# A change to a kernel

A Trainium2 kernel in Tile. Each change is traced through the code before it is run; then its result is given, and at the end why.

## The inputs

From the reference program:

~~~python
D_MODEL = 1024
BATCH = 1
SEQ = 1024
DEPTH = 1
CHUNK = 64
D_MIX = D_MODEL
N_MIXERS = 4
GROUP_W = D_MIX // N_MIXERS
POOL_CH = GROUP_W
POOL_WINDOWS = (2, 4, 8, 16)
POOL_GROUPS = len(POOL_WINDOWS)
POOL_GROUP_CH = POOL_CH // POOL_GROUPS
SGU_CH = GROUP_W
SGU_HEADS = 4
SGU_HEAD_CH = SGU_CH // SGU_HEADS
SGU_BLOCK = 128
SCONV_CH = GROUP_W
SCONV_WIDTH = 3
SSD_INNER = GROUP_W
SSD_HEADDIM = 64
SSD_HEADS = SSD_INNER // SSD_HEADDIM
SSD_GROUPS = 2
SSD_STATE = 128
SSD_CONV = 4
SSD_CHUNK = CHUNK
SSD_BC = SSD_GROUPS * SSD_STATE
SSD_CONV_CH = SSD_INNER + 2 * SSD_BC
IN_COLS = POOL_CH + 2 * SGU_CH + 3 * SCONV_CH + 2 * SSD_INNER + 2 * SSD_BC + SSD_HEADS
D_FF = ((8 * D_MODEL + 3 * 256 - 1) // (3 * 256)) * 256
EPS = 1e-6
kernel_name = 'hybrid_parallel_head_group_streaming_encoder'
_first_inputs = setup_inputs
_narrow_inputs = setup_inputs
~~~

## The kernel

This version passes the check below. Parts that the changes do not touch are left out, as marked.

~~~python
from contextlib import ExitStack
import concourse.bass as bass
import concourse.tile as tile
from concourse import mybir
from concourse.masks import make_identity
from concourse._compat import with_exitstack
F32 = mybir.dt.float32
F32R = mybir.dt.float32r
I32 = mybir.dt.int32
AF = mybir.ActivationFunctionType
ALU = mybir.AluOpType
P = 128
S = 1024
D = 1024
NK = D // P
NB = S // P
HS = 512
DFF = 2816
NF = DFF // P
EPS = 1e-6
WK = 1040
NH = 4
C_GMIX, C_GFFN, C_GFIN = 0, 8, 16
C_PB, C_PS = 24, 26
C_SCW = 28
C_CW = 34
C_CB = 58
C_NG = 64
C_SGUB = 66
C_INV = 70
NPAR = C_INV + 32
R_LG, R_LB, R_DTB, R_ALOG, R_D = 0, 256, 512, 516, 520
NROW = 524
@with_exitstack
def encoder_kernel(ctx, tc, xT, w_t, w_z, w_vd, w_u, pool_w, sgu_wT, par, row, w_out, w_gate, w_up, w_down, gfin, out):
    nc = tc.nc
    V = nc.vector
    PSUM = bass.MemoryType.PSUM
    const = ctx.enter_context(tc.tile_pool(name="const", bufs=1))
    hl = ctx.enter_context(tc.tile_pool(name="hl", bufs=1))
    acts = ctx.enter_context(tc.tile_pool(name="acts", bufs=8))
    part = const.tile([P, NPAR], F32, name="part")
    nc.sync.dma_start(out=part, in_=par)
    ident = const.tile([P, P], F32, name="ident")
    make_identity(nc, ident)
    tri = const.tile([P, P], F32, name="tri")
    nc.gpsimd.memset(tri, 1.0)
    nc.gpsimd.affine_select(out=tri, in_=tri, compare_op=ALU.is_ge, fill=0.0, base=0,
                            pattern=[[1, P]], channel_multiplier=-1)
    ones = const.tile([P, P], F32, name="ones")
    nc.gpsimd.memset(ones, 1.0)
    warm = const.tile([P, 1], F32, name="warm")
    nc.scalar.activation(out=warm, in_=ones[:, 0:1], func=AF.Square)
    def pc(c):
        return part[:, c:c + 1]
    def rsqrt(pool, x, n, tag):
        y = pool.tile([P, n], F32, name=f"rs_y_{tag}", tag=f"rs_y{n}", bufs=2)
        t = pool.tile([P, n], F32, name=f"rs_t_{tag}", tag=f"rs_t{n}", bufs=2)
        yi, xi = y.bitcast(I32), x.bitcast(I32)
        V.tensor_scalar(out=yi, in0=xi, scalar1=1, scalar2=None, op0=ALU.arith_shift_right)
        V.tensor_scalar(out=yi, in0=yi, scalar1=-1.0, scalar2=float(0x5F3759DF), op0=ALU.mult, op1=ALU.add)
        for _ in range(3):
            V.tensor_tensor(out=t, in0=y, in1=y, op=ALU.mult)
            V.scalar_tensor_tensor(out=t, in0=t, scalar=-0.5, in1=x, op0=ALU.mult, op1=ALU.mult)
            V.scalar_tensor_tensor(out=y, in0=t, scalar=1.5, in1=y, op0=ALU.add, op1=ALU.mult)
        return y
    def mm3(ps, whi, wlo, xhi, xlo, start, stop, skip=False):
        nc.tensor.matmul(ps, whi, xhi, start=start, stop=False, skip_group_check=skip)
        nc.tensor.matmul(ps, whi, xlo, start=False, stop=False, skip_group_check=skip)
        nc.tensor.matmul(ps, wlo, xhi, start=False, stop=stop, skip_group_check=skip)
    def split(src, hi, lo, scale=None, eng=None):
        if scale is None:
            nc.scalar.copy(out=hi, in_=src)
            (eng or V).tensor_tensor(out=lo, in0=src, in1=hi.bitcast(F32), op=ALU.subtract)
        else:
            nc.scalar.mul(out=hi, in_=src, mul=scale)
            V.scalar_tensor_tensor(out=lo, in0=src, scalar=scale, in1=hi.bitcast(F32),
                                   op0=ALU.mult, op1=ALU.subtract)
    def hl_tiles(k, name):
        hi = hl.tile([P, S], F32R, name=f"{name}_hi{k}", tag=f"hi{k}")
        lo = hl.tile([P, S], F32R, name=f"{name}_lo{k}", tag=f"lo{k}")
        return hi, lo
    def inv_rms(pool, psp, tag, qs, name):
        n = qs[0].shape[1] // P
        ps = psp.tile([P, 512], F32, name=f"ps_ss_{name}", tag=tag)
        for b in range(n):
            for i, q in enumerate(qs):
                nc.tensor.matmul(ps[:, b:b + 1], q[:, b * P:(b + 1) * P], ones[:, 0:1],
                                 start=(i == 0), stop=(i == len(qs) - 1))
        ms = pool.tile([P, n], F32, name=f"ms_{name}", tag=f"ms{n}", bufs=2)
        V.tensor_scalar(out=ms, in0=ps[:, :n], scalar1=1.0 / D, scalar2=EPS, op0=ALU.mult, op1=ALU.add)
        return rsqrt(pool, ms, n, name)
    def rows_by_dma(pool, psp, tag, rn, n, out, name):
        pt = psp.tile([P, 512], F32, name=f"ps_rt_{name}", tag=tag)
        nc.tensor.transpose(pt[0:n, 0:P], rn, ident)
        t = pool.tile([n, P], F32, name=f"rt_{name}", tag=f"rt{n}")
        V.tensor_copy(out=t, in_=pt[0:n, 0:P])
        dr = tc.dram_tile([1, n * P], F32, name=f"rd_{name}")
        nc.sync.dma_start(out=dr.rearrange("o (b s) -> (o b) s", b=n), in_=t)
        nc.sync.dma_start(out=out, in_=dr.to_broadcast([P, n * P]))
    mix = [acts.tile([P, S], F32, name=f"mix{i}", tag="act") for i in range(8)]
    with ExitStack() as a:
        wk = a.enter_context(tc.tile_pool(name="wk", bufs=5))
        whl = a.enter_context(tc.tile_pool(name="whl", bufs=4))
        wraw = a.enter_context(tc.tile_pool(name="wraw", bufs=2))
        bt = a.enter_context(tc.tile_pool(name="bt", bufs=1))
        sb = a.enter_context(tc.tile_pool(name="sb", bufs=1))
        psm = a.enter_context(tc.tile_pool(name="psm", bufs=5, space=PSUM))
        pss = a.enter_context(tc.tile_pool(name="pss", bufs=3, space=PSUM))
        def load_w(src, n, name, cuts=None):
            raw = wraw.tile([P, WK], F32, name=f"wr_{name}", tag="wraw")[:, :n]
            nc.sync.dma_start(out=raw, in_=src)
            hi = whl.tile([P, WK], F32R, name=f"wh_{name}", tag="whi")[:, :n]
            lo = whl.tile([P, WK], F32R, name=f"wl_{name}", tag="wlo")[:, :n]
            for c in cuts or (slice(0, n),):
                split(raw[:, c], hi[:, c], lo[:, c])
            return hi, lo
        def nat_weights(src, n, name):
            return [load_w(src[:, j * 4:(j + 1) * 4, :], 4 * n, f"{name}{j}") for j in range(2)]
        rB = bt.tile([P, S], F32, name="rB")
        vnt = bt.tile([P, NB, 256], F32, name="vnt")
        yzt = bt.tile([P, NB, 256], F32, name="yzt")
        xh, xl = [], []
        qa = [rB, yzt[:, 0:4, :].rearrange("p b c -> p (b c)")]
        first_w = None
        for k in range(NK):
            x = mix[k]
# ... lines 128 to 135 left out
        for k in range(NK):
            x = mix[k]
            q = qa[k % 2] if k < 2 else wk.tile([P, WK], F32, name=f"sq{k}", tag="wk")[:, :S]
# ... lines 139 to 141 left out
        rowt = bt.tile([P, NROW], F32, name="rowt")
        nc.sync.dma_start(out=rowt, in_=row.to_broadcast([P, NROW]))
        wTs = bt.tile([P, NH, P], F32, name="wTs")
        nc.sync.dma_start(out=wTs, in_=sgu_wT)
        nc.gpsimd.memset(wTs[64:128, :, 0:64], 0.0)
        pw = bt.tile([P, 2, P], F32, name="pw")
# ... lines 148 to 151 left out
        def proj_T(i, w_=None):
            hi, lo = w_ or load_w(w_t[i], S, f"t{i}")
            ps = [psm.tile([P, HS], F32, name=f"pt{i}_{h}", tag="mm") for h in range(2)]
            for k in range(NK):
                ks = slice(k * P, (k + 1) * P)
                for w1, x1, first, last in ((hi, xh, True, False), (hi, xl, False, False), (lo, xh, False, True)):
                    for h in range(2):
                        nc.tensor.matmul(ps[h], w1[:, ks], x1[k][:, h * HS:(h + 1) * HS],
                                         start=(k == 0 and first), stop=(k == NK - 1 and last))
            return ps
        def evac(ps, out):
            for h in range(2):
                hs = slice(h * HS, (h + 1) * HS)
                V.tensor_tensor(out=out[:, hs], in0=ps[h], in1=rB[:, hs], op=ALU.mult)
        def causal_conv(pre, taps, c0, out):
            nc.scalar.mul(out=out, in_=pre[:, 0:S], mul=pc(c0))
            for t in range(1, taps):
                V.scalar_tensor_tensor(out=out, in0=pre[:, t:t + S], scalar=pc(c0 + t), in1=out,
                                       op0=ALU.mult, op1=ALU.add)
        def proj_N(ws, n, b, name):
            ps = psm.tile([P, HS], F32, name=f"pn_{name}{b}", tag="mm")
            bs = slice(b * P, (b + 1) * P)
            for k in range(NK):
                hi, lo = (w_[:, (k % 4) * n:(k % 4 + 1) * n] for w_ in ws[k // 4])
                mm3(ps[:, :n], xh[k][:, bs], xl[k][:, bs], hi, lo, k == 0, k == NK - 1)
            return ps
        xbc = []
        def ssd_input(i, ps=None):
            ps = ps or proj_T(i)
            pre = wk.tile([P, WK], F32, name=f"pre{i}", tag="wk")
            nc.gpsimd.memset(pre[:, 0:3], 0.0)
            evac(ps, pre[:, 3:3 + S])
            c = wk.tile([P, WK], F32, name=f"cv{i}", tag="wk")[:, :S]
            causal_conv(pre, 4, C_CW + 4 * i, c)
            o = mix[6 + i] if i < 2 else bt.tile([P, S], F32, name=f"xbc{i}")
            nc.scalar.activation(out=o, in_=c, func=AF.Silu, bias=pc(C_CB + i))
            xbc.append(o)
        dt = sb.tile([P, NB, NH], F32, name="dt")
        vn = [vnt[:, b, :] for b in range(NB)]
        mv = sb.tile([P, NB, 2], F32, name="mv")
        first = proj_T(0, first_w)
        pv = [proj_N(wv, 260, b, "v") for b in range(2)]
        rn = inv_rms(sb, pss, "sm", qa, "x")
        for b in range(NB):
# ... lines 196 to 201 left out
            st = sb.tile([P, 6], F32, name=f"st{b}", tag="st", bufs=2)
# ... lines 203 to 206 left out
        mvr = sb.tile([P, NB], F32, name="mvr")
        V.tensor_scalar(out=mvr, in0=mv[:, :, 1], scalar1=EPS, scalar2=None, op0=ALU.add)
# ... lines 209 to 215 left out
        def small(name):
            return sb.tile([P, NB * NH], F32, name=name)
        dtf = dt.rearrange("p b h -> p (b h)")
        e, z, z2, pl, delta, da = (small(n) for n in ("sp_e", "sp_z", "sp_z2", "sp_p", "delta", "da"))
        V.scalar_tensor_tensor(out=e, in0=dtf, scalar=-1.0, in1=dtf, op0=ALU.mult, op1=ALU.min)
        nc.scalar.activation(out=e, in_=e, func=AF.Exp)
        V.tensor_scalar(out=z, in0=e, scalar1=2.0, scalar2=None, op0=ALU.add)
        V.reciprocal(out=z, in_=z)
        V.tensor_tensor(out=z, in0=z, in1=e, op=ALU.mult)
        V.tensor_tensor(out=z2, in0=z, in1=z, op=ALU.mult)
        V.tensor_scalar(out=pl, in0=z2, scalar1=1.0 / 17, scalar2=None, op0=ALU.mult)
        for m in (15, 13, 11, 9, 7, 5, 3):
            V.scalar_tensor_tensor(out=pl, in0=pl, scalar=1.0 / m, in1=z2, op0=ALU.add, op1=ALU.mult)
        V.scalar_tensor_tensor(out=pl, in0=pl, scalar=1.0, in1=z, op0=ALU.add, op1=ALU.mult)
        V.tensor_scalar(out=e, in0=dtf, scalar1=0.0, scalar2=None, op0=ALU.max)
        V.scalar_tensor_tensor(out=delta, in0=pl, scalar=2.0, in1=e, op0=ALU.mult, op1=ALU.add)
        av = sb.tile([P, NH], F32, name="av")
        nc.scalar.activation(out=av, in_=rowt[:, R_ALOG:R_ALOG + 4], func=AF.Exp)
        V.scalar_tensor_tensor(out=da.rearrange("p (b h) -> p b h", h=NH),
                               in0=delta.rearrange("p (b h) -> p b h", h=NH), scalar=-1.0,
                               in1=av.unsqueeze(1).to_broadcast([P, NB, NH]), op0=ALU.mult, op1=ALU.mult)
        acs, ea, te, dec, dte = (small(n) for n in ("acs", "ea", "te", "dec", "dte"))
        last = sb.tile([P, P], F32, name="last")
        V.tensor_copy(out=last, in_=ident[:, P - 1:P].to_broadcast([P, P]))
        ps = pss.tile([P, 512], F32, name="ps_acs", tag="sm")
        nc.tensor.matmul(ps[:, 0:32], tri, da, start=True, stop=True)
        V.tensor_copy(out=acs, in_=ps[:, 0:32])
        ps2 = pss.tile([P, 512], F32, name="ps_end", tag="sm")
        nc.tensor.matmul(ps2[:, 0:32], last, acs, start=True, stop=True)
        nc.scalar.activation(out=dec, in_=ps2[:, 0:32], func=AF.Exp)
        V.tensor_tensor(out=te, in0=ps2[:, 0:32], in1=acs, op=ALU.subtract)
        nc.scalar.activation(out=te, in_=te, func=AF.Exp)
        nc.scalar.activation(out=ea, in_=acs, func=AF.Exp)
        V.tensor_tensor(out=dte, in0=delta, in1=te, op=ALU.mult)
        ps3 = pss.tile([P, 512], F32, name="ps_acsT", tag="sm")
        nc.tensor.transpose(ps3[0:32, 0:P], acs, ident)
        acsT = sb.tile([32, P], F32, name="acsT")
        V.tensor_copy(out=acsT, in_=ps3[0:32, 0:P])
# ... lines 254 to 263 left out
        ss = sb.tile([P, NB * 2], F32, name="ss")
        yz = [yzt[:, b, :] for b in range(NB)]
        def per_head(t, b):
            return t[:, b * NH:(b + 1) * NH].unsqueeze(2).to_broadcast([P, NH, 64])
        def heads(t):
            return t.rearrange("p (h c) -> p h c", h=NH)
        def ssd_block(b, prev):
            bs = slice(b * P, (b + 1) * P)
            E = sb.tile([P, NH, P], F32, name=f"E{b}", tag="E", bufs=2)
# ... lines 273 to 277 left out
            pt = pss.tile([P, 512], F32, name=f"pt_x{b}", tag="sm")
# ... lines 279 to 281 left out
            xb = sb.tile([P, 512], F32, name=f"xb{b}", tag="xb", bufs=2)
            nc.scalar.copy(out=xb, in_=pt)
            pg = pss.tile([P, 512], F32, name=f"pg{b}", tag="sm")
            for g in range(2):
                nc.tensor.matmul(pg[:, g * P:(g + 1) * P], bT[g][:, bs], cT[g][:, bs], start=True, stop=True)
            Gm = sb.tile([P, 2, P], F32, name=f"Gm{b}", tag="Gm", bufs=1)
# ... lines 288 to 291 left out
            xd = sb.tile([P, 256], F32, name=f"xd{b}", tag="xd", bufs=1)
            xe = sb.tile([P, 256], F32, name=f"xe{b}", tag="xe", bufs=1)
            V.tensor_tensor(out=heads(xd), in0=heads(xb[:, 0:256]), in1=per_head(delta, b), op=ALU.mult)
            V.tensor_tensor(out=heads(xe), in0=heads(xb[:, 0:256]), in1=per_head(dte, b), op=ALU.mult)
            py = pss.tile([P, 512], F32, name=f"py{b}", tag="sm")
# ... lines 297 to 307 left out
            if prev is not None:
                yo = sb.tile([P, 256], F32, name=f"yo{b}", tag="yo", bufs=1)
# ... lines 310 to 312 left out
            for g in range(2):
                jk = sb.tile([P, P], F32, name=f"jk{b}{g}", tag="jk", bufs=1)
                nc.scalar.activation(out=jk, in_=y[:, g * P:(g + 1) * P], func=AF.Square,
                                     accum_out=ss[:, 2 * b + g:2 * b + g + 1])
            if b < NB - 1:
                pst = pss.tile([P, 512], F32, name=f"pst{b}", tag="sm")
# ... lines 319 to 321 left out
                new = sb.tile([P, 256], F32, name=f"prev{b}", tag="prev", bufs=2)
# ... lines 323 to 329 left out
        def ssd_end():
            V.tensor_scalar(out=ss, in0=ss, scalar1=1.0 / P, scalar2=EPS, op0=ALU.mult, op1=ALU.add)
            rs = rsqrt(sb, ss, NB * 2, "y")
            for b0 in range(0, NB, 2):
                pt = pss.tile([P, 512], F32, name=f"pty{b0}", tag="sm")
# ... lines 335 to 344 left out
        def gating(wu, b0):
            pt = pss.tile([P, 512], F32, name=f"ptb{b0}", tag="sm")
            for b in (b0, b0 + 1):
                pm = pss.tile([P, 512], F32, name=f"pm{b}", tag="sm")
# ... lines 349 to 351 left out
                mb = sb.tile([P, 256], F32, name=f"mb{b}", tag="mb", bufs=2)
# ... lines 353 to 362 left out
        def pooling(t):
            ps = proj_T(6 + t)
            xp = wk.tile([P, WK], F32, name=f"pp{t}", tag="wk")
# ... lines 366 to 368 left out
            for n, w in enumerate((2, 4) if t == 0 else (2, 4, 8, 16)):
                nxt = wk.tile([P, WK], F32, name=f"ps{t}_{w}", tag="wk")
# ... lines 371 to 384 left out
            for h in range(2):
                pq = pss.tile([P, 512], F32, name=f"pq{t}{h}", tag="sm")
# ... lines 387 to 390 left out
        def conv_c(t):
            gate_c[t] = wk.tile([P, WK], F32, name=f"cc{t}", tag="wk")[:, :S]
            evac(proj_T(8 + 3 * t), gate_c[t])
        def conv_h(t):
            cc = gate_c[t]
            ch = wk.tile([P, WK], F32, name=f"ch{t}", tag="wk")
            nc.gpsimd.memset(ch[:, 0:2], 0.0)
            evac(proj_T(9 + 3 * t), ch[:, 2:2 + S])
            V.tensor_tensor(out=ch[:, 2:2 + S], in0=ch[:, 2:2 + S], in1=cc, op=ALU.mult)
            causal_conv(ch, 3, C_SCW + 3 * t, cc)
            nc.gpsimd.tensor_tensor(out=cc, in0=cc, in1=rB, op=ALU.mult)
        def conv_b(t):
            ps = proj_T(10 + 3 * t)
            for h in range(2):
                hs = slice(h * HS, (h + 1) * HS)
                V.tensor_tensor(out=mix[4 + t][:, hs], in0=ps[h], in1=gate_c[t][:, hs], op=ALU.mult)
        wu = nat_weights(w_u, 256, "u")
        fill = [lambda: (gating(wu, 0), gating(wu, 2)), lambda: (gating(wu, 4), gating(wu, 6)),
                lambda: pooling(0), lambda: pooling(1), lambda: conv_c(0), lambda: conv_h(0),
                lambda: conv_c(1), lambda: conv_h(1)]
# ... lines 411 to 417 left out
    ext = ctx.enter_context(tc.tile_pool(name="ext", bufs=1, reuse_waits="tile"))
    sml = ctx.enter_context(tc.tile_pool(name="sml", bufs=1, reuse_waits="tile"))
    fp = ctx.enter_context(tc.tile_pool(name="fp", bufs=8, space=PSUM, reuse_waits="tile"))
    def bank(name):
        return fp.tile([P, HS], F32, name=name, tag="b")
# ... lines 423 to 427 left out
    T = {}
    def t_tiles(i, j, name):
        if i < 3:
            pool = ext2 if i == 2 else ext
            hi = pool.tile([P, S], F32R, name=f"{name}h{j}", tag=f"eh{i}{j}")
            lo = pool.tile([P, S], F32R, name=f"{name}l{j}", tag=f"el{i}{j}")
            return hi, lo
        return hl_tiles((i - 3) * 2 + j, name)
    def t_set(i, name):
        ts = [t_tiles(i, j, name) for j in range(2)]
        return [tuple(t[:, (kt % 2) * HS:(kt % 2 + 1) * HS] for t in ts[kt // 2]) for kt in range(4)]
    def squares(pool, d, s0, n, qa):
        src = h1[d][:, s0:s0 + n]
        if d < 2:
            nc.scalar.activation(out=qa[d], in_=src, func=AF.Square)
        else:
            q = pool.tile([P, HS], F32, name=f"q_{s0}_{n}_{d}", tag="q", bufs=2)[:, :n]
            nc.scalar.activation(out=q, in_=src, func=AF.Square)
            (V if d % 2 else nc.gpsimd).tensor_tensor(out=qa[d % 2], in0=qa[d % 2], in1=q, op=ALU.add)
    def sums(pool, n, name, tag=None, bufs=1):
        return [pool.tile([P, HS], F32, name=f"qa_{name}{i}", tag=tag or f"qa{i}", bufs=bufs)[:, :n] for i in range(2)]
    h1, rB2 = [], []
    def normed(pool, k, th, name, tag, bufs):
        t = pool.tile([P, HS], F32, name=name, tag=tag, bufs=bufs)
        V.scalar_tensor_tensor(out=t, in0=h1[k][:, th * HS:(th + 1) * HS], scalar=pc(C_GFFN + k), in1=rB2[th],
                               op0=ALU.mult, op1=ALU.mult)
        return t
    def rms_rows(rn2, th):
        r_ = sml.tile([P, HS], F32, name=f"rB2_{th}")
        rows_by_dma(sml, fp, "b", rn2, 4, r_, f"h{th}")
        rB2.append(r_)
    with tc.tile_pool(name="ro", bufs=1, side="right", reuse_waits="tile") as ro:
        wo, qa = [], []
        for th in range(2):
            qa.append(sums(sml, HS, f"h{th}"))
            hs = slice(th * HS, (th + 1) * HS)
            for d in range(NK):
                if th == 0:
                    raw = ro.tile([P, S], F32, name=f"or{d}", tag="raw", bufs=2)
                    nc.sync.dma_start(out=raw, in_=w_out[d])
                    hi = ro.tile([P, S], F32R, name=f"oh{d}")
                    lo = ro.tile([P, S], F32R, name=f"ol{d}")
                    split(raw, hi, lo)
                    wo.append((hi, lo))
                    t = acts.tile([P, S], F32, name=f"h{d}", tag="act")
# ... lines 473 to 482 left out
                if th == 1 and d == 2:
                    rms_rows(rn2, 0)
                    T[1], T[2] = t_set(0, "t1"), t_set(1, "t2")
                    for i in (1, 2):
                        for j in range(4):
                            split(normed(sml, 4 * (i - 1) + j, 0, f"n{i}{j}", "q", 2), *T[i][j])
    NP = NF // 2
    ext2 = ctx.enter_context(tc.tile_pool(name="ext2", bufs=1, reuse_waits="tile"))
    rf = ctx.enter_context(tc.tile_pool(name="rf", bufs=1, reuse_waits="tile"))
    def raw_tile(src, name):
        t = rf.tile([P, HS], F32, name=name, tag="raw", bufs=8)
        if src is not None:
            nc.sync.dma_start(out=t, in_=src)
        return t
    def w_pair(src, name, eng=None, tag="w", bufs=5):
        hi = rf.tile([P, HS], F32R, name=f"{name}h", tag=f"{tag}h", bufs=bufs)
        lo = rf.tile([P, HS], F32R, name=f"{name}l", tag=f"{tag}l", bufs=bufs)
        split(src, hi, lo, eng=eng)
        return hi, lo
    def sg_tile(name):
        return rf.tile([P, HS], F32, name=name, tag="sg", bufs=5)
    def blocks(w, c):
        return [w[2 * c + i][:, j * HS:(j + 1) * HS] for i in range(2) for j in range(2)]
    def minus(eng, out, a_, b_):
        eng.tensor_tensor(out=out, in0=a_, in1=b_, op=ALU.subtract)
    def strassen(w, c, name, done):
        a11, a12, a21, a22 = (raw_tile(s, f"r{name}{c}_{i}") for i, s in enumerate(blocks(w, c)))
        A, B, C, E = (bank(f"p{name}{c}{n}") for n in "ABCE")
        G = nc.gpsimd
        def product(i, src, ps, first, eng=None):
            hi, lo = w_pair(src, f"w{name}{c}_{i}", eng)
            for kt in range(4):
                ks = slice(kt * P, (kt + 1) * P)
                mm3(ps, hi[:, ks], lo[:, ks], *T[i][kt], first and kt == 0, kt == 3, not first)
        product(1, a11, A, True)
        c11 = sg_tile(f"{name}{c}11")
        nc.scalar.copy(out=c11, in_=A)
        product(2, a12, B, True)
        V.tensor_tensor(out=c11, in0=c11, in1=B, op=ALU.add)
        done(0, c11)
        s1, s2 = raw_tile(None, f"s1{name}{c}"), raw_tile(None, f"s2{name}{c}")
        G.tensor_tensor(out=s1, in0=a21, in1=a22, op=ALU.add)
        minus(G, s2, s1, a11)
        minus(G, a21, a11, a21)
        minus(G, a12, a12, s2)
        product(4, a22, C, True)
        product(6, s2, A, False)
        c12 = sg_tile(f"{name}{c}12")
        nc.scalar.copy(out=c12, in_=A)
        product(5, s1, E, True)
        product(7, a21, A, False)
        u3 = sml.tile([P, HS], F32, name=f"u3{name}{c}", tag="q", bufs=2)
        nc.scalar.copy(out=u3, in_=A)
        c22, c21 = sg_tile(f"{name}{c}22"), sg_tile(f"{name}{c}21")
        V.tensor_tensor(out=c22, in0=u3, in1=E, op=ALU.add)
        done(3, c22)
        V.tensor_tensor(out=c21, in0=u3, in1=C, op=ALU.add)
        done(2, c21)
        product(3, a12, E, False)
        V.tensor_tensor(out=c12, in0=c12, in1=E, op=ALU.add)
        done(1, c12)
    def g_split(g):
        return [w_pair(t, f"g{t.name}", tag=f"g{i}", bufs=1) for i, t in enumerate(g)]
    def load_down(c):
        wd = {}
        for dh in range(2):
            for i in range(2):
                f = 2 * c + i
                wd[i, dh] = w_pair(raw_tile(w_down[f * P:(f + 1) * P, dh * HS:(dh + 1) * HS], f"rd{f}{dh}"), f"wd{f}{dh}")
        return wd
    def down(c, gs, wd, d, s0, n):
        ps = bank(f"pd{c}_{s0}_{d}")[:, :n]
        ds_ = slice((d % 4) * P, (d % 4 + 1) * P)
        o = s0 % HS
        for i in range(2):
            hi, lo = gs[2 * i + s0 // HS]
            wh, wl = wd[i, d // 4]
            mm3(ps, wh[:, ds_], wl[:, ds_], hi[:, o:o + n], lo[:, o:o + n], i == 0, i == 1)
        V.tensor_tensor(out=h1[d][:, s0:s0 + n], in0=ps, in1=h1[d][:, s0:s0 + n], op=ALU.add)
    w0 = {}
    for n, (w, i) in enumerate(((w_gate, 0), (w_up, 0), (w_gate, 1), (w_up, 1))):
        for j in range(2):
            m = 2 * n + j
            src = raw_tile(w[i][:, j * HS:(j + 1) * HS], f"r0{m}")
            w0[n, j] = w_pair(src, f"w0{m}", **({} if m < 5 else dict(tag=f"g{m - 5}", bufs=1)))
    g = [None] * 4
    def plain(n, th, ks):
        i, up = n // 2, n % 2
        ps = bank(f"p0{th}{n}")
        for q, k in enumerate(ks):
            hi, lo = w0[n, k // 4]
            cs = slice((k % 4) * P, (k % 4 + 1) * P)
            mm3(ps, hi[:, cs], lo[:, cs], *b_of[th][k // 4][k % 4], q == 0, q == 7)
        if not up:
            g[2 * i + th] = sg_tile(f"g0{i}{th}")
            nc.scalar.activation(out=g[2 * i + th], in_=ps, func=AF.Silu)
        else:
            t = g[2 * i + th]
            V.tensor_tensor(out=t, in0=t, in1=ps, op=ALU.mult)
    b_of = [[T[1], T[2]], None]
    plain(0, 0, range(8))
    rn2 = inv_rms(sml, fp, "b", qa[1], "h1")
# ... lines 585 to 588 left out
    T[3], T[5], T[6], T[4] = t_set(2, "t3"), t_set(3, "t5"), t_set(4, "t6"), t_set(5, "t4")
    b12s = t_set(6, "b12")
    t3f = []
    n12, n22 = [], []
    for j in range(4):
        n12.append(normed(rf, j, 1, f"n12{j}", "raw", 8))
        split(n12[j], *b12s[j])
        n22.append(normed(rf, 4 + j, 1, f"n22{j}", "raw", 8))
        split(n22[j], *T[3][j])
    for j in range(4):
        if j < 2:
            t = rf.tile([P, HS], F32, name=f"t7f{j}", tag=f"g3{'hl'[j]}")
        else:
            t = sml.tile([P, HS], F32, name=f"t7f{j}", tag=f"qa{j - 2}")
        minus(nc.gpsimd, t, n22[j], n12[j])
        t3f.append(t)
        n11 = normed(sml, j, 0, f"n11{j}", "q", 2)
        minus(nc.gpsimd, n11, n12[j], n11)
        split(n11, *T[5][j])
        minus(nc.gpsimd, n12[j], n22[j], n11)
        split(n12[j], *T[6][j])
        n21 = normed(sml, 4 + j, 0, f"n21{j}", "q", 2)
        minus(nc.gpsimd, n21, n21, n12[j])
        split(n21, *T[4][j])
    b_of[1] = [b12s, T[3]]
    for n in range(4):
        plain(n, 1, [0, 4, 1, 5, 2, 6, 3, 7])
    T[7] = t_set(6, "t7")
    for j in range(4):
        split(t3f[j], *T[7][j])
    gs = g_split(g)
    for c in range(1, NP):
        g = [None] * 4
        def gate_done(i, t):
            nc.scalar.activation(out=t, in_=t, func=AF.Silu)
            g[i] = t
        def up_done(i, t):
            nc.gpsimd.tensor_tensor(out=g[i], in0=g[i], in1=t, op=ALU.mult)
        strassen(w_gate, c, "g", gate_done)
        wd = load_down(c - 1)
        for dh in range(2):
            for th in range(2):
                for d in range(4):
                    down(c - 1, gs, wd, dh * 4 + d, th * HS, HS)
        strassen(w_up, c, "u", up_done)
        gs = g_split(g)
    c = NP - 1
    hn = []
    for b in range(NB):
        t = ext.tile([P, S], F32, name=f"hn{b}", tag=f"e{'hl'[b % 2]}{b // 4}{b // 2 % 2}")
# ... lines 639 to 644 left out
    gf = hl.tile([P, S], F32, name="gf", tag="hi4")
    nc.sync.dma_start(out=gf, in_=gfin.to_broadcast([P, S]))
    wd = load_down(c)
    ss = sml.tile([P, 2, NB], F32, name="ssf")
    ms = sml.tile([P, NB], F32, name="msf")
    def block(b):
        bs = slice(b % 4 * P, (b % 4 + 1) * P)
        for q in range(2):
            qs = slice(q * HS, (q + 1) * HS)
            ps = bank(f"pn{b}{q}")
            for i in range(2):
                hi, lo = gs[2 * i + b // 4]
                mm3(ps, hi[:, bs], lo[:, bs], *wd[i, q], i == 0, i == 1)
            V.tensor_tensor(out=hn[b][:, qs], in0=ps, in1=hn[b][:, qs], op=ALU.add)
            jk = sml.tile([P, HS], F32, name=f"jk{b}{q}", tag="q", bufs=2)
            nc.scalar.activation(out=jk, in_=hn[b][:, qs], func=AF.Square, accum_out=ss[:, q, b:b + 1])
    def norm(b0, n):
        bs = slice(b0, b0 + n)
        m = ms[:, bs]
        V.tensor_tensor(out=m, in0=ss[:, 0, bs], in1=ss[:, 1, bs], op=ALU.add)
        V.tensor_scalar(out=m, in0=m, scalar1=1.0 / D, scalar2=EPS, op0=ALU.mult, op1=ALU.add)
        r = rsqrt(sml, m, n, f"f{b0}")
        for b in range(b0, b0 + n):
            for q in range(2):
                t = hn[b][:, q * HS:(q + 1) * HS]
                (V if b == NB - 1 and q else nc.gpsimd).tensor_tensor(out=t, in0=t, in1=gf[:, q * HS:(q + 1) * HS],
                                                                      op=ALU.mult)
        for b in range(b0, b0 + n):
            if b == NB - 1:
                for q in range(2):
                    t = hn[b][:, q * HS:(q + 1) * HS]
                    if q:
                        V.tensor_scalar(out=t, in0=t, scalar1=r[:, b - b0:b - b0 + 1], scalar2=None, op0=ALU.mult)
                    else:
                        nc.scalar.mul(out=t, in_=t, mul=r[:, b - b0:b - b0 + 1])
                    nc.sync.dma_start(out=out[b * P:(b + 1) * P, q * HS:(q + 1) * HS], in_=t)
            else:
                nc.scalar.mul(out=hn[b], in_=hn[b], mul=r[:, b - b0:b - b0 + 1])
                nc.sync.dma_start(out=out[b * P:(b + 1) * P, :], in_=hn[b])
# ... lines 684 to 689 left out
def _layout(i):
# ... lines 691 to 693 left out
    def tiles(m, width):
        k, n = m.shape
        return f(m.reshape(k // P, P, n // width, width).transpose(2, 1, 0, 3))
    def cols(v, n):
        return f(v).reshape(n, P).T
# ... lines 699 to 701 left out
    w_t = np.concatenate([w[:, c_x], w[:, c_bc], w[:, c_pool], *conv], axis=1)
# ... lines 703 to 708 left out
    par = np.concatenate([
        cols(i["norm_mix_g"], 8), cols(i["norm_ffn_g"], 8), cols(i["final_norm_g"], 8),
        cols(i["pool_b"], 2), cols(i["pool_scale"], 2), sc, cw, cols(i["ssd_conv_b"], 6),
        cols(i["ssd_norm_g"], 2), f(i["sgu_b"])[0].T, inv[0], inv[1]], axis=1)
    row = np.concatenate([f(i[n]).reshape(1, -1) for n in
                          ("sgu_ln_g", "sgu_ln_b", "ssd_dt_bias", "ssd_a_log", "ssd_d")], axis=1)
    return {
        "xT": f(f(i["x"])[0].T),
        "w_t": tiles(w_t, P).reshape(14, P, S),
        "w_z": nat(w[:, c_z]),
# ... lines 719 to 724 left out
        "w_out": tiles(f(i["w_out"])[0], P).reshape(NK, P, S),
        "w_gate": tiles(f(i["w_gate"])[0], P).reshape(NF, P, S),
        "w_up": tiles(f(i["w_up"])[0], P).reshape(NF, P, S),
        "w_down": f(i["w_down"])[0],
        "gfin": f(i["final_norm_g"]).reshape(1, D),
    }
def kernel(**inputs):
    import numpy as np
    import concourse.bacc as bacc
    from concourse.bass_utils import run_bass_kernel_spmd
    nc = bacc.Bacc("TRN2", target_bir_lowering=False, num_devices=1, dynamic_dma_scratch_size=256)
    arrays, args = {}, []
    for name, a in _layout(inputs).items():
        arrays[f"in_{name}"] = a
        args.append(nc.dram_tensor(f"in_{name}", a.shape, mybir.dt.from_np(a.dtype), kind="ExternalInput").ap())
    args.append(nc.dram_tensor("out", (S, D), F32, kind="ExternalOutput").ap())
    with tile.TileContext(nc) as tc:
        encoder_kernel(tc, *args)
    r = run_bass_kernel_spmd(nc, [arrays], core_ids=[0])
    return r.results[0]["out"][None]
~~~

## The check

Each version is built for the chip and then run in the instruction-level simulator with its race detector on. The run must end, and the outputs must be finite and agree with the reference within bounds. A version can fail by a data race, a semaphore race, a deadlock, NaN or inf, wrong values, a read of memory that it has not written, or a refusal by the build. The simulator fills memory that was never written with NaN and refuses most reads of bytes that still belong to an earlier tile. Tile gives a tile its slot at its first write; tiles of one tag take their slots in the order in which the code first writes them, while other ready work may be reordered; a deadlock over slots is found when the kernel is built.

## Change 1, to the kernel above

~~~diff
--- before.py
+++ after.py
@@ -17,6 +17,7 @@
 HS = 512
 DFF = 2816
 NF = DFF // P
+NP = NF // 2 - 1
 EPS = 1e-6
 WK = 1040
 NH = 4
@@ -32,30 +33,24 @@
 R_LG, R_LB, R_DTB, R_ALOG, R_D = 0, 256, 512, 516, 520
 NROW = 524
 @with_exitstack
-def encoder_kernel(ctx, tc, xT, w_t, w_z, w_vd, w_u, pool_w, sgu_wT, par, row, w_out, w_gate, w_up, w_down, gfin, out):
+def encoder_kernel(ctx, tc, xT, w_t, w_z, w_vd, w_u, pool_w, sgu_wT, par, row, w_out, w_gate, w_up, w_dp, w_dl, gfin, out):
     nc = tc.nc
     V = nc.vector
     PSUM = bass.MemoryType.PSUM
     const = ctx.enter_context(tc.tile_pool(name="const", bufs=1))
     hl = ctx.enter_context(tc.tile_pool(name="hl", bufs=1))
     acts = ctx.enter_context(tc.tile_pool(name="acts", bufs=8))
-    part = const.tile([P, NPAR], F32, name="part")
-    nc.sync.dma_start(out=part, in_=par)
+    gffn = const.tile([P, NK], F32, name="gffn")
+    nc.sync.dma_start(out=gffn, in_=par[:, C_GFFN:C_GFFN + NK])
     ident = const.tile([P, P], F32, name="ident")
     make_identity(nc, ident)
-    tri = const.tile([P, P], F32, name="tri")
-    nc.gpsimd.memset(tri, 1.0)
-    nc.gpsimd.affine_select(out=tri, in_=tri, compare_op=ALU.is_ge, fill=0.0, base=0,
-                            pattern=[[1, P]], channel_multiplier=-1)
-    ones = const.tile([P, P], F32, name="ones")
+    ones = const.tile([P, 1], F32, name="ones")
     nc.gpsimd.memset(ones, 1.0)
     warm = const.tile([P, 1], F32, name="warm")
-    nc.scalar.activation(out=warm, in_=ones[:, 0:1], func=AF.Square)
-    def pc(c):
-        return part[:, c:c + 1]
+    nc.scalar.activation(out=warm, in_=ones, func=AF.Square)
     def rsqrt(pool, x, n, tag):
-        y = pool.tile([P, n], F32, name=f"rs_y_{tag}", tag=f"rs_y{n}", bufs=2)
-        t = pool.tile([P, n], F32, name=f"rs_t_{tag}", tag=f"rs_t{n}", bufs=2)
+        y = pool.tile([P, n], F32, name=f"rs_y_{tag}", tag="rs_y", bufs=2)
+        t = pool.tile([P, n], F32, name=f"rs_t_{tag}", tag="rs_t", bufs=2)
         yi, xi = y.bitcast(I32), x.bitcast(I32)
         V.tensor_scalar(out=yi, in0=xi, scalar1=1, scalar2=None, op0=ALU.arith_shift_right)
         V.tensor_scalar(out=yi, in0=yi, scalar1=-1.0, scalar2=float(0x5F3759DF), op0=ALU.mult, op1=ALU.add)
@@ -85,15 +80,15 @@
         ps = psp.tile([P, 512], F32, name=f"ps_ss_{name}", tag=tag)
         for b in range(n):
             for i, q in enumerate(qs):
-                nc.tensor.matmul(ps[:, b:b + 1], q[:, b * P:(b + 1) * P], ones[:, 0:1],
+                nc.tensor.matmul(ps[:, b:b + 1], q[:, b * P:(b + 1) * P], ones,
                                  start=(i == 0), stop=(i == len(qs) - 1))
-        ms = pool.tile([P, n], F32, name=f"ms_{name}", tag=f"ms{n}", bufs=2)
+        ms = pool.tile([P, n], F32, name=f"ms_{name}", tag="ms", bufs=2)
         V.tensor_scalar(out=ms, in0=ps[:, :n], scalar1=1.0 / D, scalar2=EPS, op0=ALU.mult, op1=ALU.add)
         return rsqrt(pool, ms, n, name)
-    def rows_by_dma(pool, psp, tag, rn, n, out, name):
+    def rows_by_dma(pool, psp, tag, rn, n, out, name, rt=None, bufs=1):
         pt = psp.tile([P, 512], F32, name=f"ps_rt_{name}", tag=tag)
         nc.tensor.transpose(pt[0:n, 0:P], rn, ident)
-        t = pool.tile([n, P], F32, name=f"rt_{name}", tag=f"rt{n}")
+        t = pool.tile([n, P], F32, name=f"rt_{name}", tag=rt or f"rt{n}", bufs=bufs)
         V.tensor_copy(out=t, in_=pt[0:n, 0:P])
         dr = tc.dram_tile([1, n * P], F32, name=f"rd_{name}")
         nc.sync.dma_start(out=dr.rearrange("o (b s) -> (o b) s", b=n), in_=t)
@@ -107,6 +102,10 @@
         sb = a.enter_context(tc.tile_pool(name="sb", bufs=1))
         psm = a.enter_context(tc.tile_pool(name="psm", bufs=5, space=PSUM))
         pss = a.enter_context(tc.tile_pool(name="pss", bufs=3, space=PSUM))
+        part = bt.tile([P, NPAR], F32, name="part")
+        nc.sync.dma_start(out=part, in_=par)
+        def pc(c):
+            return part[:, c:c + 1]
         def load_w(src, n, name, cuts=None):
             raw = wraw.tile([P, WK], F32, name=f"wr_{name}", tag="wraw")[:, :n]
             nc.sync.dma_start(out=raw, in_=src)
@@ -120,6 +119,10 @@
         rB = bt.tile([P, S], F32, name="rB")
         vnt = bt.tile([P, NB, 256], F32, name="vnt")
         yzt = bt.tile([P, NB, 256], F32, name="yzt")
+        tri = bt.tile([P, P], F32, name="tri")
+        nc.gpsimd.memset(tri, 1.0)
+        nc.gpsimd.affine_select(out=tri, in_=tri, compare_op=ALU.is_ge, fill=0.0, base=0,
+                                pattern=[[1, P]], channel_multiplier=-1)
         xh, xl = [], []
         qa = [rB, yzt[:, 0:4, :].rearrange("p b c -> p (b c)")]
         first_w = None
@@ -417,6 +420,7 @@
         conv_b(1)
     ext = ctx.enter_context(tc.tile_pool(name="ext", bufs=1, reuse_waits="tile"))
     sml = ctx.enter_context(tc.tile_pool(name="sml", bufs=1, reuse_waits="tile"))
+    NM = 6
     fp = ctx.enter_context(tc.tile_pool(name="fp", bufs=8, space=PSUM, reuse_waits="tile"))
     def bank(name):
         return fp.tile([P, HS], F32, name=name, tag="b")
@@ -441,25 +445,25 @@
         if d < 2:
             nc.scalar.activation(out=qa[d], in_=src, func=AF.Square)
         else:
-            q = pool.tile([P, HS], F32, name=f"q_{s0}_{n}_{d}", tag="q", bufs=2)[:, :n]
+            q = pool.tile([P, HS], F32, name=f"q_{s0}_{n}_{d}", tag="m", bufs=NM)[:, :n]
             nc.scalar.activation(out=q, in_=src, func=AF.Square)
             (V if d % 2 else nc.gpsimd).tensor_tensor(out=qa[d % 2], in0=qa[d % 2], in1=q, op=ALU.add)
-    def sums(pool, n, name, tag=None, bufs=1):
-        return [pool.tile([P, HS], F32, name=f"qa_{name}{i}", tag=tag or f"qa{i}", bufs=bufs)[:, :n] for i in range(2)]
+    def sums(name):
+        return [sml.tile([P, HS], F32, name=f"qa_{name}{i}", tag="m", bufs=NM) for i in range(2)]
     h1, rB2 = [], []
     def normed(pool, k, th, name, tag, bufs):
         t = pool.tile([P, HS], F32, name=name, tag=tag, bufs=bufs)
-        V.scalar_tensor_tensor(out=t, in0=h1[k][:, th * HS:(th + 1) * HS], scalar=pc(C_GFFN + k), in1=rB2[th],
+        V.scalar_tensor_tensor(out=t, in0=h1[k][:, th * HS:(th + 1) * HS], scalar=gffn[:, k:k + 1], in1=rB2[th],
                                op0=ALU.mult, op1=ALU.mult)
         return t
     def rms_rows(rn2, th):
-        r_ = sml.tile([P, HS], F32, name=f"rB2_{th}")
-        rows_by_dma(sml, fp, "b", rn2, 4, r_, f"h{th}")
+        r_ = sml.tile([P, HS], F32, name=f"rB2_{th}", tag="m", bufs=NM)
+        rows_by_dma(sml, fp, "b", rn2, 4, r_, f"h{th}", "m", NM)
         rB2.append(r_)
     with tc.tile_pool(name="ro", bufs=1, side="right", reuse_waits="tile") as ro:
         wo, qa = [], []
         for th in range(2):
-            qa.append(sums(sml, HS, f"h{th}"))
+            qa.append(sums(f"h{th}"))
             hs = slice(th * HS, (th + 1) * HS)
             for d in range(NK):
                 if th == 0:
@@ -485,86 +489,132 @@
                     T[1], T[2] = t_set(0, "t1"), t_set(1, "t2")
                     for i in (1, 2):
                         for j in range(4):
-                            split(normed(sml, 4 * (i - 1) + j, 0, f"n{i}{j}", "q", 2), *T[i][j])
-    NP = NF // 2
+                            split(normed(sml, 4 * (i - 1) + j, 0, f"n{i}{j}", "m", NM), *T[i][j])
+    NR, NW = 6, 4
     ext2 = ctx.enter_context(tc.tile_pool(name="ext2", bufs=1, reuse_waits="tile"))
     rf = ctx.enter_context(tc.tile_pool(name="rf", bufs=1, reuse_waits="tile"))
     def raw_tile(src, name):
-        t = rf.tile([P, HS], F32, name=name, tag="raw", bufs=8)
+        t = rf.tile([P, HS], F32, name=name, tag="raw", bufs=NR)
         if src is not None:
             nc.sync.dma_start(out=t, in_=src)
         return t
-    def w_pair(src, name, eng=None, tag="w", bufs=5):
+    def w_pair(src, name, eng=None, tag="w", bufs=NW):
         hi = rf.tile([P, HS], F32R, name=f"{name}h", tag=f"{tag}h", bufs=bufs)
         lo = rf.tile([P, HS], F32R, name=f"{name}l", tag=f"{tag}l", bufs=bufs)
         split(src, hi, lo, eng=eng)
         return hi, lo
     def sg_tile(name):
-        return rf.tile([P, HS], F32, name=name, tag="sg", bufs=5)
+        return sml.tile([P, HS], F32, name=name, tag="m", bufs=NM)
     def blocks(w, c):
         return [w[2 * c + i][:, j * HS:(j + 1) * HS] for i in range(2) for j in range(2)]
     def minus(eng, out, a_, b_):
         eng.tensor_tensor(out=out, in0=a_, in1=b_, op=ALU.subtract)
-    def strassen(w, c, name, done):
+    def strassen(w, c, name, done, between):
         a11, a12, a21, a22 = (raw_tile(s, f"r{name}{c}_{i}") for i, s in enumerate(blocks(w, c)))
-        A, B, C, E = (bank(f"p{name}{c}{n}") for n in "ABCE")
+        A, B, E = (bank(f"p{name}{c}{n}") for n in "ABE")
         G = nc.gpsimd
-        def product(i, src, ps, first, eng=None):
-            hi, lo = w_pair(src, f"w{name}{c}_{i}", eng)
+        last, steps = {}, [iter(())]
+        def product(i, src, ps):
+            hi, lo = w_pair(src, f"w{name}{c}_{i}")
+            first = id(ps) not in last
+            last[id(ps)] = i
             for kt in range(4):
                 ks = slice(kt * P, (kt + 1) * P)
                 mm3(ps, hi[:, ks], lo[:, ks], *T[i][kt], first and kt == 0, kt == 3, not first)
-        product(1, a11, A, True)
-        c11 = sg_tile(f"{name}{c}11")
-        nc.scalar.copy(out=c11, in_=A)
-        product(2, a12, B, True)
-        V.tensor_tensor(out=c11, in0=c11, in1=B, op=ALU.add)
+                if kt % 2:
+                    next(steps[0], None)
+        def part(n):
+            t = sg_tile(f"{name}{c}{n}")
+            nc.scalar.copy(out=t, in_=A)
+            return t
+        def plus(t, ps):
+            V.tensor_tensor(out=t, in0=t, in1=ps, op=ALU.add)
+        product(1, a11, A)
+        c11 = part(11)
+        product(2, a12, B)
+        plus(c11, B)
         done(0, c11)
-        s1, s2 = raw_tile(None, f"s1{name}{c}"), raw_tile(None, f"s2{name}{c}")
+        s1 = raw_tile(None, f"s1{name}{c}")
+        G.tensor_tensor(out=s1, in0=a21, in1=a22, op=ALU.add)
+        minus(G, a21, a11, a21)
+        product(5, s1, E)
+        minus(G, s1, s1, a11)
+        minus(G, a12, a12, s1)
+        steps[0] = between(0)
+        next(steps[0])
+        product(6, s1, A)
+        c12 = part(12)
+        product(7, a21, A)
+        c22 = part(22)
+        plus(c22, E)
+        done(3, c22)
+        steps[0] = between(1)
+        next(steps[0])
+        product(4, a22, A)
+        done(2, A)
+        product(3, a12, E)
+        plus(c12, E)
+        done(1, c12)
+    def g_split(g, c):
+        g11, g12, g21, g22 = g
+        X = {}
+        def put(i, src):
+            X[i] = w_pair(src, f"x{c}_{i}", tag=f"g{i - 1}", bufs=1)
+        put(1, g11)
+        put(2, g21)
+        t1, t2 = sg_tile(f"xt1{c}"), sg_tile(f"xt2{c}")
+        minus(V, t1, g12, g11)
+        minus(V, t2, g22, t1)
+        put(6, t2)
+        put(5, t1)
+        minus(V, g12, g22, g12)
+        put(7, g12)
+        minus(V, g21, g21, t2)
+        put(4, g21)
+        put(3, g22)
+        return X
+    R, dh, dl = (rf.tile([P, 7, P], dt, name=n) for n, dt in (("rd", F32), ("dh", F32R), ("dl", F32R)))
+    AT = {1: 2, 2: 3, 5: 0, 6: 1, 7: 4, 4: 5, 3: 6}
+    def down(c, X, dp):
+        nc.sync.dma_start(out=R[:, 2:6, :], in_=w_dp[c, dp])
+        G = nc.gpsimd
+        s1, s2, a11, a12, a21, a22, s4 = (R[:, i, :] for i in range(7))
         G.tensor_tensor(out=s1, in0=a21, in1=a22, op=ALU.add)
         minus(G, s2, s1, a11)
         minus(G, a21, a11, a21)
-        minus(G, a12, a12, s2)
-        product(4, a22, C, True)
-        product(6, s2, A, False)
-        c12 = sg_tile(f"{name}{c}12")
-        nc.scalar.copy(out=c12, in_=A)
-        product(5, s1, E, True)
-        product(7, a21, A, False)
-        u3 = sml.tile([P, HS], F32, name=f"u3{name}{c}", tag="q", bufs=2)
-        nc.scalar.copy(out=u3, in_=A)
-        c22, c21 = sg_tile(f"{name}{c}22"), sg_tile(f"{name}{c}21")
-        V.tensor_tensor(out=c22, in0=u3, in1=E, op=ALU.add)
-        done(3, c22)
-        V.tensor_tensor(out=c21, in0=u3, in1=C, op=ALU.add)
-        done(2, c21)
-        product(3, a12, E, False)
-        V.tensor_tensor(out=c12, in0=c12, in1=E, op=ALU.add)
-        done(1, c12)
-    def g_split(g):
-        return [w_pair(t, f"g{t.name}", tag=f"g{i}", bufs=1) for i, t in enumerate(g)]
-    def load_down(c):
-        wd = {}
-        for dh in range(2):
-            for i in range(2):
-                f = 2 * c + i
-                wd[i, dh] = w_pair(raw_tile(w_down[f * P:(f + 1) * P, dh * HS:(dh + 1) * HS], f"rd{f}{dh}"), f"wd{f}{dh}")
-        return wd
-    def down(c, gs, wd, d, s0, n):
-        ps = bank(f"pd{c}_{s0}_{d}")[:, :n]
-        ds_ = slice((d % 4) * P, (d % 4 + 1) * P)
-        o = s0 % HS
-        for i in range(2):
-            hi, lo = gs[2 * i + s0 // HS]
-            wh, wl = wd[i, d // 4]
-            mm3(ps, wh[:, ds_], wl[:, ds_], hi[:, o:o + n], lo[:, o:o + n], i == 0, i == 1)
-        V.tensor_tensor(out=h1[d][:, s0:s0 + n], in0=ps, in1=h1[d][:, s0:s0 + n], op=ALU.add)
+        minus(G, s4, a12, s2)
+        split(R[:, 0:4, :], dh[:, 0:4, :], dl[:, 0:4, :])
+        split(R[:, 4:7, :], dh[:, 4:7, :], dl[:, 4:7, :])
+        A, B, E = (bank(f"pd{c}{dp}{n}") for n in "ABE")
+        def product(i, ps, first):
+            mm3(ps, dh[:, AT[i], :], dl[:, AT[i], :], *X[i], first, True, not first)
+        def add(d, th, ps):
+            t = h1[d][:, th * HS:(th + 1) * HS]
+            V.tensor_tensor(out=t, in0=ps, in1=t, op=ALU.add)
+        product(1, A, True)
+        add(dp, 0, A)
+        product(2, B, True)
+        add(dp, 0, B)
+        product(5, E, True)
+        yield
+        product(6, A, False)
+        add(dp, 1, A)
+        yield
+        product(7, A, False)
+        add(dp + 4, 1, A)
+        add(dp + 4, 1, E)
+        yield
+        product(4, A, False)
+        add(dp + 4, 0, A)
+        yield
+        product(3, E, False)
+        add(dp, 1, E)
     w0 = {}
     for n, (w, i) in enumerate(((w_gate, 0), (w_up, 0), (w_gate, 1), (w_up, 1))):
         for j in range(2):
             m = 2 * n + j
             src = raw_tile(w[i][:, j * HS:(j + 1) * HS], f"r0{m}")
-            w0[n, j] = w_pair(src, f"w0{m}", **({} if m < 5 else dict(tag=f"g{m - 5}", bufs=1)))
+            w0[n, j] = w_pair(src, f"w0{m}", **({} if m < NW else dict(tag=f"g{m - NW}", bufs=1)))
     g = [None] * 4
     def plain(n, th, ks):
         i, up = n // 2, n % 2
@@ -591,23 +641,20 @@
     t3f = []
     n12, n22 = [], []
     for j in range(4):
-        n12.append(normed(rf, j, 1, f"n12{j}", "raw", 8))
+        n12.append(normed(rf, j, 1, f"n12{j}", "raw", NR))
         split(n12[j], *b12s[j])
-        n22.append(normed(rf, 4 + j, 1, f"n22{j}", "raw", 8))
+        n22.append(normed(rf, 4 + j, 1, f"n22{j}", "raw", NR))
         split(n22[j], *T[3][j])
     for j in range(4):
-        if j < 2:
-            t = rf.tile([P, HS], F32, name=f"t7f{j}", tag=f"g3{'hl'[j]}")
-        else:
-            t = sml.tile([P, HS], F32, name=f"t7f{j}", tag=f"qa{j - 2}")
+        t = rf.tile([P, HS], F32, name=f"t7f{j}", tag=f"g{5 + j // 2}{'hl'[j % 2]}")
         minus(nc.gpsimd, t, n22[j], n12[j])
         t3f.append(t)
-        n11 = normed(sml, j, 0, f"n11{j}", "q", 2)
+        n11 = normed(sml, j, 0, f"n11{j}", "m", NM)
         minus(nc.gpsimd, n11, n12[j], n11)
         split(n11, *T[5][j])
         minus(nc.gpsimd, n12[j], n22[j], n11)
         split(n12[j], *T[6][j])
-        n21 = normed(sml, 4 + j, 0, f"n21{j}", "q", 2)
+        n21 = normed(sml, 4 + j, 0, f"n21{j}", "m", NM)
         minus(nc.gpsimd, n21, n21, n12[j])
         split(n21, *T[4][j])
     b_of[1] = [b12s, T[3]]
@@ -616,23 +663,24 @@
     T[7] = t_set(6, "t7")
     for j in range(4):
         split(t3f[j], *T[7][j])
-    gs = g_split(g)
-    for c in range(1, NP):
+    X = g_split(g, 0)
+    for c in range(1, NP + 1):
         g = [None] * 4
         def gate_done(i, t):
-            nc.scalar.activation(out=t, in_=t, func=AF.Silu)
-            g[i] = t
+            if i == 2:
+                g[i] = sg_tile(f"g{c}21")
+                nc.scalar.activation(out=g[i], in_=t, func=AF.Silu)
+            else:
+                nc.scalar.activation(out=t, in_=t, func=AF.Silu)
+                g[i] = t
         def up_done(i, t):
-            nc.gpsimd.tensor_tensor(out=g[i], in0=g[i], in1=t, op=ALU.mult)
-        strassen(w_gate, c, "g", gate_done)
-        wd = load_down(c - 1)
-        for dh in range(2):
-            for th in range(2):
-                for d in range(4):
-                    down(c - 1, gs, wd, dh * 4 + d, th * HS, HS)
-        strassen(w_up, c, "u", up_done)
-        gs = g_split(g)
-    c = NP - 1
+            (V if i in (1, 2) else nc.gpsimd).tensor_tensor(out=g[i], in0=g[i], in1=t, op=ALU.mult)
+        strassen(w_gate, c, "g", gate_done, lambda i: down(c - 1, X, i))
+        strassen(w_up, c, "u", up_done, lambda i: down(c - 1, X, 2 + i))
+        if c < NP:
+            X = g_split(g, c)
+        else:
+            gs = [w_pair(t, f"x{c}_{i}", tag=f"g{i}", bufs=1) for i, t in enumerate(g)]
     hn = []
     for b in range(NB):
         t = ext.tile([P, S], F32, name=f"hn{b}", tag=f"e{'hl'[b % 2]}{b // 4}{b // 2 % 2}")
@@ -644,7 +692,10 @@
         hn.append(t)
     gf = hl.tile([P, S], F32, name="gf", tag="hi4")
     nc.sync.dma_start(out=gf, in_=gfin.to_broadcast([P, S]))
-    wd = load_down(c)
+    wd = {}
+    for q in range(2):
+        for i in range(2):
+            wd[i, q] = w_pair(raw_tile(w_dl[i, :, q * HS:(q + 1) * HS], f"rl{i}{q}"), f"wl{i}{q}", tag=f"g{4 + 2 * i + q}" if i + q < 2 else "w", bufs=1 if i + q < 2 else NW)
     ss = sml.tile([P, 2, NB], F32, name="ssf")
     ms = sml.tile([P, NB], F32, name="msf")
     def block(b):
@@ -656,7 +707,7 @@
                 hi, lo = gs[2 * i + b // 4]
                 mm3(ps, hi[:, bs], lo[:, bs], *wd[i, q], i == 0, i == 1)
             V.tensor_tensor(out=hn[b][:, qs], in0=ps, in1=hn[b][:, qs], op=ALU.add)
-            jk = sml.tile([P, HS], F32, name=f"jk{b}{q}", tag="q", bufs=2)
+            jk = sml.tile([P, HS], F32, name=f"jk{b}{q}", tag="m", bufs=NM)
             nc.scalar.activation(out=jk, in_=hn[b][:, qs], func=AF.Square, accum_out=ss[:, q, b:b + 1])
     def norm(b0, n):
         bs = slice(b0, b0 + n)
@@ -712,6 +763,7 @@
         cols(i["ssd_norm_g"], 2), f(i["sgu_b"])[0].T, inv[0], inv[1]], axis=1)
     row = np.concatenate([f(i[n]).reshape(1, -1) for n in
                           ("sgu_ln_g", "sgu_ln_b", "ssd_dt_bias", "ssd_a_log", "ssd_d")], axis=1)
+    w_d = f(i["w_down"])[0].reshape(NF, P, D)
     return {
         "xT": f(f(i["x"])[0].T),
         "w_t": tiles(w_t, P).reshape(14, P, S),
@@ -725,7 +777,8 @@
         "w_out": tiles(f(i["w_out"])[0], P).reshape(NK, P, S),
         "w_gate": tiles(f(i["w_gate"])[0], P).reshape(NF, P, S),
         "w_up": tiles(f(i["w_up"])[0], P).reshape(NF, P, S),
-        "w_down": f(i["w_down"])[0],
+        "w_dp": f(w_d[:NF - 2].reshape(NP, 2, P, 2, 4, P).transpose(0, 4, 2, 3, 1, 5)[:, :, :, [0, 0, 1, 1], [0, 1, 0, 1]]),
+        "w_dl": w_d[NF - 2:],
         "gfin": f(i["final_norm_g"]).reshape(1, D),
     }
 def kernel(**inputs):
~~~

### Trace

**Step 1. Hunks in order.**
- `NP = NF // 2 - 1` (10) becomes a module name; parameter `w_down` becomes `w_dp, w_dl`.
- `part` and `tri` move to pool `bt`; `gffn` [P,8] is new; `ones` shrinks to [P,1].
- `rsqrt` and `ms` use tags without the size; `rows_by_dma` takes a tag and bufs.
- `sml`: `q`, `qa*`, `rB2_*`, `rt` and the `sg` tiles share tag `m`, 6 slots.
- `rf`: `raw` 8→6, `w` 5→4, `g0..g6` at 1, new `R, dh, dl` of [P,7,P].
- `strassen`: three banks, new product order, `between` generators.
- `g_split` makes seven operands; `down` becomes a Strassen-Winograd generator.
- `n12`/`n22` use 6 `raw` slots; `t7f` use `g5`, `g6`.
- Main loop, final weights and the host layout follow.

**Step 2. Moved constants.** Are bytes read before a write? `part` is loaded in `bt` before `pc` is defined, and the printed `pc` calls lie inside the `with` block. `normed` now reads `gffn[:, k:k + 1]`, loaded by `par[:, C_GFFN:C_GFFN + NK]`, the same columns 8..15. `inv_rms` uses `ones` as one column, its old slice. Left-out lines (parts of `ssd_block`, `gating`, others) might use `ones` or `pc`; nothing printed settles that, so it is not guessed at.

**Step 3. Shared `rs_y`.** In `sb`, up to three results can now use two slots. `rn` and the probable layer-norm result come before `rs` of `ssd_end`. Their printed readers do not depend on `rs`; the gating closures stand in `fill[0..1]`. The call order at lines 411-417 is unseen. Nothing printed shows a cycle.

**Step 4. Tag `m`, early phase.** In `ro`, the live tiles at th=1, d=2 are the two `qa_h1`, `rB2_0`, and the short-lived `rt`, `q` and `normed`: at most six, with the short ones freeing themselves. `qa_h0` dies at its `inv_rms`. Later `rB2_0`, `rB2_1`, `g00`, `g10` are four, leaving two for `n11` and `n21`; each is freed by its own splits. `plain(n, 1)` adds two after the row tiles die. `g_split` adds `t1`, `t2` to four g tiles: exactly six.

**Step 5. Tag `m`, main loop.** Gate leaves c11, c12, c22 and `g{c}21`: four. Up adds c11 (five), c12 (six), then c22 as a seventh. Must c11 be gone? `done(0, c11)` multiplies it into `g[0]`; that depends on `plus(c11, B)` from product 2, emitted before c22, and on no slot held by c22. The slot returns. At `g_split`, c12 and c22 of up are consumed, so `t1`, `t2` fit again. Next gate's c11 needs a g tile released by `put`; `put` needs the old X slots, whose last readers are the downs run inside the up call. No circle forms.

**Step 6. Tag `raw`: eight tiles in six slots.** `n12` and `n22` are written alternately for j=0..3: the sixth is `n22[2]`, the seventh `n12[3]`. Both `n12[0]` and `n22[0]` are read in the second loop, which stands later in the code. Is that a deadlock? The seventh write needs one release. Release of `n22[0]` needs `minus(t, n22[0], n12[0])` and `minus(n12[0], n22[0], n11)`; release of `n12[0]` needs the latter plus `split(n12[0], *T[6][0])`. Their inputs are `t7f0` in `g5h` (unused by `w0`, which takes `g0..g3`), `n11_0` in a free `m` slot, and T5/T6 tiles in `hi0..lo3`. None needs `n12[3]` or `n22[3]`. No same-tag tile behind the blocked one is required either. Since first writes of one tag keep code order and other ready work may move ahead, iteration j=0 runs and frees two slots. The wait is real but not circular; it rests on that reordering.

**Step 7. `strassen` values.** Bank A gets products 1, 6, 7, 4; E gets 5, 3; B gets 2. `first = id(ps) not in last` gives start only to 1, 2, 5. After 6, A = P1+P6, copied as c12; after 7, A adds P7, copied as c22, plus E = P5. After 4, A = U3+P4, given to `done(2, A)`; the old code also added C to u3. E ends as P5+P3, added to c12. Writers of A between reads are ordered by Tile's dependencies. The Trainium skill's PSUM page says a matmul without `first_mm` adds where the written bit is set, and these bits are set. The interleaved down products start groups in other tiles, which have their own banks, so they clear nothing in A or E. Operands: s1 = a21+a22, a21 becomes a11-a21, s1 becomes s2 after product 5's split, a12 becomes a12-s2. Right.

**Step 8. Generators.** `down` yields four times. `next(steps[0])` reaches yield 1; product 6 resumes twice (yields 2, 3), product 7 twice (yield 4, end). The same for products 4 and 3. So dp 0, 1 finish in gate and 2, 3 in up, for c-1 = 0..9. `X` and `c` are bound as arguments when `between` is called, before `X` is replaced.

**Step 9. `down` values and layout.** `w_dp` axes after the transpose are (c, dp, p, dh, i, col); the index lists give a11, a12, a21, a22 at `R[:, 2:6]`. Slots 0, 1, 6 are written by the sums before both splits read them. `AT` maps 5→s1, 6→s2, 7→changed a21, 3→s4. In `g_split`, t1 = g12-g11, t2 = g22-t1, g12 becomes g22-g12, g21 becomes g21-t2, so P4 is added with plus. The adds give C11 = P1+P2, C12 = U2+P5+P3, C22 = U3+P5, C21 = U3+P4. d = dh·4+dp matches `dp` and `dp + 4`. The single-buffer R, dh, dl are reused only behind tracked reads.

**Step 10. Banks.** Strassen's three and down's three make six of eight; strassen's B is free before the second down, so three more fit. `done(2, A)` reads PSUM on ScalarE (gate) and on VectorE (up, `i in (1, 2)`); the GpSimd cases 0 and 3 read SBUF only, as the Trainium skill's PSUM page demands.

**Step 11. SBUF bytes, late phase.** const 552, hl 65536, acts 32768, ext 32768, ext2 16384; sml 12288 plus about 192; rf 12288+16384+28672+10752 = 68096. The sum is 228584. The chip has 229376 and `dynamic_dma_scratch_size=256` leaves about 229120 if that is the whole reserve. Rounding the smallest tiles to 32 bytes adds about 150. It fits, narrowly.

**Step 12. End.** Loop c = 1..10; c = 10 makes `gs` in `g0..g3`; `wd` takes `g4`, `g6`, `g5` and one `w` slot, after X of c = 9 is read out. `w_dl` holds rows 20, 21. Argument order matches the dictionary.

**Step 13. Forecast.** No fault stands. The riskiest new access is the first write of `n12[3]` in a full `raw` tag, closed by `split(n12[j], *T[6][j])` at j=0, which needs nothing later in that tag. The tight space sum and the unseen uses of `ones` remain as doubt. A pass is expected.

Verdict before the run: it passes the check (chance of passing: 77 in 100).

### Result

The version passed the check.

## Why change 1 passed

A near version deadlocked:

~~~text
DeadlockException: Deadlock detected!
Tile gf_8453 (needed by I-8454, InstDMACopy from kernel.py::693) is waiting for a slot of tag 'hi4' of pool 'hl' (bufs=1); all of that tag's slots are held by t4_hi4_3285.
Tile s2g1_3585 (needed by I-3587, InstTensorTensor from kernel.py::509) is waiting for a slot of tag 'raw' of pool 'rf' (bufs=5); all of that tag's slots are held by rg1_0_3537, rg1_1_3539, rg1_2_3541, rg1_3_3543, s1g1_3584.
Tile rd03_3910 (needed by I-3911, InstDMACopy from kernel.py::577) is waiting for a slot of tag 'rd' of pool 'rf' (bufs=1); all of that tag's slots are held by rd02_3833.
[cut]
~~~

From that version to this one (the hunks that bear on the fault; 7 others are left out):

~~~diff
--- before.py
+++ after.py
@@ -489,5 +491,5 @@
                         for j in range(4):
                             split(normed(sml, 4 * (i - 1) + j, 0, f"n{i}{j}", "m", NM), *T[i][j])
-    NR, NW = 5, 3
+    NR, NW = 6, 4
     ext2 = ctx.enter_context(tc.tile_pool(name="ext2", bufs=1, reuse_waits="tile"))
     rf = ctx.enter_context(tc.tile_pool(name="rf", bufs=1, reuse_waits="tile"))
@@ -533,14 +535,14 @@
         plus(c11, B)
         done(0, c11)
-        s1, s2 = raw_tile(None, f"s1{name}{c}"), raw_tile(None, f"s2{name}{c}")
+        s1 = raw_tile(None, f"s1{name}{c}")
         G.tensor_tensor(out=s1, in0=a21, in1=a22, op=ALU.add)
-        minus(G, s2, s1, a11)
         minus(G, a21, a11, a21)
-        minus(G, a12, a12, s2)
-        product(6, s2, A)
-        c12 = part(12)
+        product(5, s1, E)
+        minus(G, s1, s1, a11)
+        minus(G, a12, a12, s1)
         steps[0] = between(0)
         next(steps[0])
-        product(5, s1, E)
+        product(6, s1, A)
+        c12 = part(12)
         product(7, a21, A)
         c22 = part(22)
@@ -572,20 +574,19 @@
         put(3, g22)
         return X
-    AT = {1: 0, 2: 1, 4: 2, 7: 3, 5: 4, 6: 5, 3: 6}
+    R, dh, dl = (rf.tile([P, 7, P], dt, name=n) for n, dt in (("rd", F32), ("dh", F32R), ("dl", F32R)))
+    AT = {1: 2, 2: 3, 5: 0, 6: 1, 7: 4, 4: 5, 3: 6}
     def down(c, X, dp):
-        R = rf.tile([P, 7, P], F32, name=f"rd{c}{dp}", tag="rd")
-        nc.sync.dma_start(out=R[:, 0:4, :], in_=w_dp[c, dp])
+        nc.sync.dma_start(out=R[:, 2:6, :], in_=w_dp[c, dp])
         G = nc.gpsimd
-        a = [R[:, i, :] for i in range(7)]
-        G.tensor_tensor(out=a[4], in0=a[3], in1=a[2], op=ALU.add)
-        minus(G, a[5], a[4], a[0])
-        minus(G, a[3], a[0], a[3])
-        minus(G, a[6], a[1], a[5])
-        hi = rf.tile([P, 7, P], F32R, name=f"dh{c}{dp}", tag="dh")
-        lo = rf.tile([P, 7, P], F32R, name=f"dl{c}{dp}", tag="dl")
-        split(R, hi, lo)
+        s1, s2, a11, a12, a21, a22, s4 = (R[:, i, :] for i in range(7))
+        G.tensor_tensor(out=s1, in0=a21, in1=a22, op=ALU.add)
+        minus(G, s2, s1, a11)
+        minus(G, a21, a11, a21)
+        minus(G, s4, a12, s2)
+        split(R[:, 0:4, :], dh[:, 0:4, :], dl[:, 0:4, :])
+        split(R[:, 4:7, :], dh[:, 4:7, :], dl[:, 4:7, :])
         A, B, E = (bank(f"pd{c}{dp}{n}") for n in "ABE")
         def product(i, ps, first):
-            mm3(ps, hi[:, AT[i], :], lo[:, AT[i], :], *X[i], first, True, not first)
+            mm3(ps, dh[:, AT[i], :], dl[:, AT[i], :], *X[i], first, True, not first)
         def add(d, th, ps):
             t = h1[d][:, th * HS:(th + 1) * HS]
~~~

A tight place is tag `raw` inside `strassen`, which `NR, NW = 6, 4` cuts from eight slots. In the near version `raw` had five. The message shows them held by `rg1_0` to `rg1_3` and `s1g1`, while `s2g1` waits.

No holder could leave. a11 and s1 are read by `minus(G, s2, s1, a11)` itself, and a12 by `minus(G, a12, a12, s2)`. a21 and a22 free only through the splits of products 7 and 4. The code writes their `w` tiles after those of `product(6, s2, A)`, and tiles of one tag are first written in code order. So `s2` waits on tiles that wait on `s2`.

Here `product(5, s1, E)` stands first, and then `minus(G, s1, s1, a11)` turns s1 into s2 in its own bytes. Tile's tracking makes that overwrite wait for the split's read. One `strassen` therefore needs five `raw` tiles and has six slots. Either cure alone is not run. The original kernel kept six names, with `bufs=8`.

The `rd03` and `gf` lines are likely consequences. `R` is now allocated once, so it takes no new slot for each call.

The code-order rule comes from the check's text; the holders come from the message. The simulator pass settles nothing about the chip.

The trace in hindsight. The forecast was right, but partly by another place. Step 6 decided it, on the eight `n12`/`n22` tiles in six slots. The near version passed that spot with five, since its five holders are already `rg1_0` to `rg1_3` and `s1g1`; this supports the reordering that step 6 rested on. The deadlock came in `strassen`. Step 7 read that in-place s1 only for values and did not count its five `raw` tiles, so step 13 named a lesser risk.

At least two releases are stated too simply. Step 6 leaves out a reader of `n12[0]`, `minus(nc.gpsimd, n21, n21, n12[j])`, and step 4 says that `n11` is freed by its own splits, though `minus(nc.gpsimd, n12[j], n22[j], n11)` reads it too. At j=0 neither reader needs `n12[3]` or `n22[3]`, so both conclusions stand. The byte sum recounts to 228584.

The pass settles the doubts over space and, for this check, the unseen uses of `ones`. Steps 2 and 3 rested on left-out lines, and step 11 on a guessed scratch reserve.

To carry over. When a change cuts the slots of a tag, count per call the tiles alive when each new one is first written, and check whether any holder's release needs that very tile, also through the write order of another tag such as `w`.
